# A change to a kernel

A Trainium2 kernel in raw Bass. Each change is traced through the code before it is run; then its result is given, and at the end why.

## The inputs

From the reference program:

~~~python
D_MODEL = 1024
BATCH = 1
SEQ = 256
DEPTH = 1
D_MIX = D_MODEL
D_A = D_MIX // 2
D_B = D_MIX - D_A
A_GROUPS = 8
A_GROUP_DIM = D_A // A_GROUPS
CHUNK = 128
B_HEADS = 8
HEAD_DIM = D_B // B_HEADS
DILATED_BRANCHES = ((128, 1), (512, 4), (2048, 16))
ROPE_THETA = 10000.0
D_IN = 2 * D_A + 3 * D_B
N_KEYS = 128
N_EXPERTS = N_KEYS * N_KEYS
PEER_HEADS = 8
PEER_TOPK = 16
D_KEY = 256
PEER_TOKEN_BLOCK = 128
EPS = 1e-6
DEPTH_2 = 2
CHUNK_2 = 64
QBLOCK = 128
HEAD_DIM_2 = 64
HEADS_A = 8
HEADS_B = 8
WIDTH_A = HEADS_A * HEAD_DIM_2
WIDTH_B = HEADS_B * HEAD_DIM_2
D_MIX_2 = WIDTH_A + WIDTH_B
IDX_HEADS = 8
IDX_DIM = 64
TOPK_MAX = 256
N_BUCKETS = 32
MAX_DISTANCE = 128
ALPHA = (2.0 * DEPTH_2) ** 0.25
DN_BETA = (8.0 * DEPTH_2) ** -0.25
LN_EPS = 1e-5
SPLIT_SIZES = (WIDTH_A, WIDTH_A, WIDTH_A, WIDTH_A,
               WIDTH_B, WIDTH_B, WIDTH_B, WIDTH_B,
               IDX_HEADS * IDX_DIM, IDX_DIM, IDX_HEADS)
N_IN = int(sum(SPLIT_SIZES))
def setup_inputs(seed=0):
    out = dict(first_inputs(seed))
    for name, value in second_inputs(seed + 1).items():
        if name != "x":
            out[name + "_2"] = value
    return out
def setup_inputs(seed=0):
    import zlib
    import numpy as np
    out = dict(_drawn_inputs(seed))
    spreads = {}
    factors = {'ln_v_g': 3.63,
     'ln_v_b': 3.498,
     'b_spatial': 3.227,
     'out_norm_a_g': 3.397,
     'out_norm_b_g': 3.49,
     'norm2_g': 3.085,
     'final_norm_g': 2.819,
     'rel_bias_2': 6.848}
    for name, (base, spread) in spreads.items():
        noise = np.random.default_rng([zlib.crc32(name.encode()), seed]).standard_normal(out[name].shape)
        drawn = base * np.exp(spread * noise) if base else spread * noise
        out[name] = __import__('jax').numpy.asarray(drawn.astype(out[name].dtype))
    for name, factor in factors.items():
        out[name] = (out[name] * factor).astype(out[name].dtype)
    return out
~~~

## The kernel

This version passes the check below. Parts that the changes do not touch are left out, as marked.

~~~python
import math
from contextlib import ExitStack
import numpy as np
import concourse.bass as bass
from concourse import mybir
F32 = mybir.dt.float32
F32R = mybir.dt.float32r
F16 = mybir.dt.float16
U32 = mybir.dt.uint32
ALU = mybir.AluOpType
ACT = mybir.ActivationFunctionType
AX = mybir.AxisListType
P = 128
T = 256
NB = T // P
D = 1024
# ... lines 17 to 19 left out
NK = 128
TOPK = 16
LAYERS = 2
EPS = 1e-6
# ... lines 24 to 28 left out
SLOTS = 3
UNIT = 1024
TD = 224
# ... lines 32 to 39 stand in the diff
DOWN_TURNS = 20
GATE_PARTS = 2
GATE_SCALE = 2.0 ** 14
# ... lines 43 to 49 left out
def constants():
# ... lines 51 to 56 left out
    rows = lambda a: a.reshape(NB, P, -1).transpose(1, 0, 2).reshape(P, -1)
# ... lines 58 to 62 left out
    parts["iota"] = np.tile(np.arange(P), (P, 1))
# ... lines 64 to 83 left out
    return where, np.concatenate([np.asarray(a, np.float32) for a in parts.values()], 1)
EARLY = 2 * NB * HD + NB * T + SPAN
U_IN = 0
U_OUT = U_IN + 20
U_QUERY = U_OUT + 8
U_PEER1 = U_QUERY + 16
U_AMID = U_PEER1 + U_AHEAD
U_DOWN = U_PEER1 + NK
U_LAYER = U_DOWN + NK
UNITS_PER_LAYER = 9 * 4 + 1 + 8
U_KI = [U_LAYER + layer * UNITS_PER_LAYER + 4 for layer in range(LAYERS)]
TURN_AT = 6 * DOWN_TURNS + 2
# ... lines 96 to 107 stand in the diff
def first_plan():
    before = {3: [("relative", 0)], 10: [("turned", 0)], 11: [("scores", 0)], 13: [("scores", 1), ("exps", 0)],
              15: [("probs", 0), ("exps", 1)], 16: [("values", 0), ("moments_v", 0)],
# ... lines 111 to 122 left out
LAYER_GROUPS = ["qI", "kI", "qA", "kA", "qB", "kB", "vB", "vA", "gA", "gB"]
def layer_plan():
    before = {6: [("turn_w", 0)], 7: [("index", 0), ("top", 0)], 9: [("index", 1)], 10: [("bias", 0)],
              14: [("stick_z", 0)], 15: [("stick_z", 1)], 16: [("top", 1), ("stick_exp", 0)], 17: [("stick_exp", 1)],
              18: [("stick_ln", 0)], 19: [("stick_ln", 1)],
              20: [("stick_sp", 0), ("stick_sp", 1)], 21: [("tail", 0)], 22: [("tail", 1)],
              23: [("tail_exp", 0), ("scores", 0)], 24: [("tail_exp", 1)], 25: [("exps", 0)],
              27: [("probs", 0), ("bias", 1)], 28: [("values", 0)], 29: [("scores", 1)],
# ... lines 131 to 138 left out
def amid_after(quad):
    if quad == QUADS - 1:
        return AMID - 1
    j = quad - FIRST_AMID
    return j if 0 <= j < AMID - 1 else None
def finished_before(quad):
# ... lines 145 to 162 stand in the diff
    if g < G_QUERY:
        return U_OUT + 4 * (g - G_OUT + 1)
    if g < G_LAYER:
        return U_QUERY + 4 * (g - G_QUERY + 1)
    layer, j = divmod(g - G_LAYER, G_PER_LAYER)
# ... lines 168 to 174 stand in the diff
        sb = lambda name, shape, dt=F32: ctx.enter_context(nc.sbuf_tensor(name, shape, dt))
        psum = lambda name, shape: ctx.enter_context(nc.psum_tensor(name, shape, F32))
        sem = lambda name: ctx.enter_context(nc.semaphore(name))
# ... lines 178 to 181 left out
        flat = sb("H", [P, NK * T])
        H = flat[:, 0:NK * TD].rearrange("p (a t) -> p a t", t=TD)
# ... lines 184 to 189 left out
        ident, iota, suffix, ones = const("ident"), const("iota"), const("suffix"), const("ones")
# ... lines 191 to 194 left out
        X = sb("X", [P, NB, D])
# ... lines 196 to 199 left out
        RB = sb("RB", [P, T])
# ... lines 201 to 204 left out
        ring = sb("ring", [P, SLOTS, UNIT])
        ringh = sb("ringh", [P, SLOTS, UNIT], F32R)
        ringl = sb("ringl", [P, SLOTS, UNIT], F32R)
        stat = sb("stat", [P, NB, 16])
# ... lines 209 to 220 left out
        GP = sb("GP", [P, GATE_PARTS, T], F16)
        ln_eps = sb("ln_eps", [P, 1])
        at = [0]
        def place(n):
            v = flat[:, at[0]:at[0] + n]
            at[0] += n
            assert at[0] <= NK * T
            return v
        XN = place(2048).rearrange("p (b d) -> p b d", b=NB)
# ... lines 230 to 258 left out
        IXF = place(512).rearrange("p (b n k) -> p b n k", b=NB, n=2 * NH)
        SC = place(256).rearrange("p (b h k) -> p b h k", b=NB, h=NH)
        CI = place(256).bitcast(U32).rearrange("p (b h k) -> p b h k", b=NB, h=NH)
        CH = IX.rearrange("p b (a h) k -> p a b h k", a=2)
        PICK = place(768).rearrange("p (a b n) -> p a b n", a=3, b=NB)
        CWK = QT.rearrange("p n t -> p (n t)").rearrange("p (b h k) -> p b h k", b=NB, h=NH)
# ... lines 265 to 276 stand in the diff
        KW, KD = place(256), PICKT[:, 2, :]
        TM = [place(1024).rearrange("p (b d) -> p b d", b=NB) for _ in range(4)]
        VAT, GAT, VBT, GBT = TM
        Z = place(3072).rearrange("p (h q) -> p h q", h=NH)
        SP_ = place(3072).rearrange("p (h q) -> p h q", h=NH)
# ... lines 282 to 290 left out
        W4 = psum("W4", [P, 4, 512])
# ... lines 292 to 297 left out
        A8 = A4[:, :, :].rearrange("p b (c t) -> p (b c) t", c=2)
# ... lines 299 to 301 left out
        slot_in = [sem(f"slot_in{n}") for n in range(SLOTS)]
        unit_used = sem("unit_used")
# ... lines 304 to 316 left out
        gmax_ready, gexp_done, pick_ready, pickT_done, pickT_ready = (sem(n) for n in (
            "gmax_ready", "gexp_done", "pick_ready", "pickT_done", "pickT_ready"))
        u_gelu = sem("u_gelu")
        hot_ready, gate_done, gate_act, gate_dve = sem("hot_ready"), sem("gate_done"), sem("gate_act"), sem("gate_dve")
# ... lines 321 to 328 stand in the diff
        r_ready, rb_done, rb_ready, x_back = sem("r_ready"), sem("rb_done"), sem("rb_ready"), sem("x_back")
        end_turned, end_kept = sem("end_turned"), sem("end_kept")
        rel_done, rel_out = sem("rel_done"), sem("rel_out")
# ... lines 332 to 339 left out
        hi_done, lo_done, tr_lo = sem("hi_done"), sem("lo_done"), sem("tr_lo")
# ... lines 341 to 348 left out
        def _(sp):
            unit = [0]
            def load(src):
                u = unit[0]
                if u >= SLOTS:
                    sp.wait_ge(lo_done, u - SLOTS + 1)
# ... lines 355 to 394 left out
            for tb in range(NB):
                for half in range(2):
                    c = slice(half * 512, (half + 1) * 512)
                    sp.wait_ge(layer_x, 2 * NB * (LAYERS - 1) + 2 * tb + half + 1)
                    sp.dma_start(out[0, tb * P:(tb + 1) * P, c], X[:, tb, c]).then_inc(x_done, 16)
            sp.wait_ge(x_done, 16 * 2 * NB)
        @block.gpsimd
        def _(pool):
            pool.memset(zeros[:], 0.0).then_inc(zero_ready, 1)
            pool.memset(ln_eps[:], LN_EPS).then_inc(eps_set, 1)
            pool.dma_start(gain[:, 0:3, :].rearrange("p a c -> p (a c)"), cols).then_inc(small_in[1], 16)
            pool.dma_start(w_idx[:, :, :, :].rearrange("p l c n -> p (l c n)"), w2_wi).then_inc(late_in, 16)
            pool.dma_start(relb[0:BUCKETS, :], rel_bias).then_inc(late_in, 16)
            def split_low(u):
                slot = u % SLOTS
                pool.wait_ge(hi_done, u + 1)
                pool.tensor_tensor(ringl[:, slot, :], ring[:, slot, :], ringh[:, slot, :].bitcast(F32), ALU.subtract)\
                    .then_inc(lo_done, 1)
            for u in range(U_PEER1):
                split_low(u)
                if u == 0:
                    pool.dma_start(cst_early, consts[:, 0:EARLY]).then_inc(small_in[0], 16)
                if u == SLOTS - 1:
                    pool.dma_start(LV, rows[:, 0:1024]).then_inc(small_in[2], 16)
                    pool.dma_start(bias_s[:], bsT).then_inc(small_in[3], 16)
                if u == 2 * SLOTS:
                    pool.dma_start(WST.rearrange("p g q -> p (g q)"), wsT).then_inc(wst_in, 16)
                    pool.dma_start(keysT.rearrange("p a k -> p (a k)"), skT).then_inc(wst_in, 16)
# ... lines 423 to 433 stand in the diff
                if u == 4 * SLOTS:
# ... lines 435 to 473 stand in the diff
            pool.dma_start(LNW, lng2[0]).then_inc(ln_in, 16)
            pool.wait_ge(lo_done, U_LAYER + SLOTS - 1)
            split_low(U_LAYER + SLOTS - 1)
            pool.wait_ge(skew_out, 16)
            pool.dma_start(BT, bass.AP(skewed.tensor, T - P - 1, [[TABLE, P], [SPAN, NH], [1, 3 * P]])).then_inc(bias_in, 16)
# ... lines 479 to 487 left out
        def _(pe):
            unit = [0]
            grp = [0]
            def used(ins):
                ins.then_inc(unit_used, 1)
# ... lines 493 to 705 left out
            def ahead(i, s):
                pe.wait_ge(lo_done, SLOTS * i + (U_PEER1 + s + 1))
                pe.wait_ge(u_gelu, SLOTS * i + (s + 1))
                up((U_PEER1 + s) % SLOTS, s)
# ... lines 710 to 722 left out
            for q in range(QUADS):
# ... lines 724 to 735 left out
                if j is not None:
                    if j == 0:
                        pe.wait_ge(u_gelu, SLOTS + U_AHEAD)
                    pe.wait_ge(lo_done, U_AMID + j + 1)
# ... lines 740 to 742 left out
            pe.wait_ge(lo_done, U_DOWN + 1)
            pe.wait_ge(hl_done, 1)
            down(U_DOWN % SLOTS, 0, first=True)
            pe.wait_ge(lo_done, U_DOWN + 2)
            pe.wait_ge(hl_done, 2)
            down((U_DOWN + 1) % SLOTS, 1)
            with pe.Fori(0, DOWN_TURNS) as i:
                for n in range(2, 8):
                    pe.wait_ge(lo_done, 6 * i + (U_DOWN + n + 1))
                    pe.wait_ge(hl_done, 6 * i + (n + 1))
                    down((U_DOWN + n) % SLOTS, n % 2)
            for n in range(6 * DOWN_TURNS + 2, NK):
                pe.wait_ge(lo_done, U_DOWN + n + 1)
                pe.wait_ge(hl_done, n + 1)
                down((U_DOWN + n) % SLOTS, n % 2, final=n == NK - 1)
                if n == TURN_AT:
                    pe.wait_ge(x_in, 32)
                    for c in range(KC):
                        for tb in range(NB):
# ... lines 762 to 768 stand in the diff
            unit[0] = U_LAYER
            grp[0] = G_LAYER
# ... lines 771 to 935 left out
        def _(act):
            steps = [0]
            squares = [0]
            def step(ins):
                ins.then_inc(act_step, 1)
                steps[0] += 1
                act.wait_ge(act_step, steps[0])
            def rms(tb, src, junk, width, slot):
                step(act.activation(junk, src, ACT.Square, accum_out=stat[:, tb, slot:slot + 1]))
                step(act.activation(stat[:, tb, slot + 1:slot + 2], stat[:, tb, slot:slot + 1], ACT.Copy,
                                    scale=1.0 / width, bias=EPS))
# ... lines 947 to 964 left out
            def transposed_high(n, g, chunks=range(KC), seen=0):
                for at, c in enumerate(chunks, seen):
                    act.wait_ge(tr_done, KC // 2 * n + at // 2 + 1)
                    scale = 1.0 if g is None else gain[:, g, c:c + 1]
# ... lines 969 to 980 left out
            for step_name, arg in first_plan():
# ... lines 982 to 1001 left out
                elif step_name == "exps":
                    act.wait_ge(att_max, arg + 1)
                    for h in range(NH):
                        sm = (SM, SM1)[arg][:, h, :]
                        last = act.activation(sm, sm, ACT.Exp, bias=nmax[:, arg, h:h + 1],
                                              accum_out=lsum[:, arg, h:h + 1])
# ... lines 1008 to 1031 left out
            for tb in range(NB):
# ... lines 1033 to 1036 left out
                act.activation(stat[:, tb, 7:8], stat[:, tb, 0:1], ACT.Copy, scale=1.0 / D, bias=EPS).then_inc(half_sq, 1)
# ... lines 1038 to 1041 left out
                act.activation(stat[:, tb, 2:3], stat[:, tb, 1:2], ACT.Sqrt).then_inc(sqrt_done, 1)
            split_high(U_QUERY + SLOTS)
            act.wait_ge(kept, NB)
            act.dma_start(x_kept.rearrange("(b p) d -> p b d", p=P), X[:]).then_inc(x_saved, 16)
# ... lines 1046 to 1051 left out
            split_high(U_PEER1 + SLOTS)
            for tb in range(NB):
                act.wait_ge(keys_done, tb + 1)
                act.activation(SS[:, tb, 0:8, :].rearrange("p n k -> p (n k)"),
# ... lines 1056 to 1082 stand in the diff
            act.wait_ge(end_turned, 1)
            act.activation(gain[:, 3, :], A8[:, 4, 0:KC], ACT.Copy).then_inc(end_kept, 1)
            act.wait_ge(rest_in, 16)
            act.wait_ge(pickT_ready, 1)
            act.activation(IOTA, iota, ACT.Copy).then_inc(iota_set, 1)
            def last_hots(quad):
# ... lines 1089 to 1092 left out
                act.wait_ge(hot_abs, (4 - HOTS_BY_VECTOR) * (quad + 1))
                hot = FIRST_HOT[:, quad % 2, HOTS_BY_VECTOR:4, :]
                act.activation(hot, hot, ACT.Relu, scale=-1.0, bias=1.0).then_inc(hot_act, 1)
            def copy_gates(quad):
                c = U_AHEAD + finished_before(quad)
                act.wait_ge(gate_dve, quad + 3)
                act.activation(H[:, c:NK, 4 * quad:4 * quad + 4],
                               W4[:, quad % 2, :].rearrange("p (t e) -> p e t", t=4)[:, c:NK, :],
                               ACT.Copy, scale=1.0 / GATE_SCALE).then_inc(gate_act, 1)
            act.nop().then_inc(gate_act, 2)
            act.wait_ge(x_saved, 16)
            def column_high(col, part):
                act.wait_ge(h_final, col + 1)
                act.activation(HP[:, part, TD:2 * TD], H[:, bass.ds(col, 1), :].rearrange("p a t -> p (a t)"), ACT.Copy)\
                    .then_inc(hh_done, 1)
            def next_high(unit, slot_count, slot):
# ... lines 1109 to 1130 stand in the diff
                j = amid_after(q)
                if j is not None:
                    gated = gated_before(j)
                    act.wait_ge(unit_used, U_AMID + j + 1)
                    if j >= 2:
                        act.wait_ge(col_done, j - 1)
# ... lines 1137 to 1146 stand in the diff
                    u = U_DOWN + n + SLOTS
                    act.wait_ge(unit_used, 6 * i + (U_DOWN + n + 1))
                    column_high(6 * i + (n + 2), n % 2)
                    next_high(6 * i + (U_DOWN + n + 1), 32 * i + 16 * (u // SLOTS + 1), u % SLOTS)
            step(act.activation(primer[:, 0:1], zeros[:, 0:1], ACT.Sqrt))
            for n in range(6 * DOWN_TURNS, NK - 1):
                u = U_DOWN + n + SLOTS
                act.wait_ge(unit_used, U_DOWN + n + 1)
                if n == TURN_AT:
                    act.wait_ge(hl_done, -(-KC * T // TD))
# ... lines 1157 to 1162 left out
            for p in range(KC // 2 + 1):
                if p < KC // 2 - 1:
                    act.wait_ge(pair_done, p + 1)
                elif p == KC // 2 - 1:
                    act.wait_ge(unit_used, U_LAYER)
                for c in FIRST_CHUNKS[2 * p:2 * p + 2]:
                    act.activation(XTF[:, c, 0:TD], DOWN[c][:, 0:TD], ACT.Copy).then_inc(xt_kept, 1)
# ... lines 1170 to 1179 left out
            for layer in range(LAYERS):
# ... lines 1181 to 1185 left out
                for step_name, arg in layer_plan():
# ... lines 1187 to 1194 left out
                    elif step_name == "out":
# ... lines 1196 to 1209 left out
                        else:
                            for tb in range(NB):
                                scale = 1.0 if layer else stat[:, tb, 3:4]
# ... lines 1213 to 1232 left out
                    elif step_name == "exps":
                        keys = P * (arg + 1)
                        act.wait_ge(att_max, r + 1)
                        for h in range(NH):
                            last = act.activation(SM[:, h, 0:keys], SM[:, h, 0:keys], ACT.Exp, bias=nmax[:, 0, h:h + 1],
                                                  accum_out=lsum[:, 0, h:h + 1])
# ... lines 1239 to 1249 left out
                for tb in range(NB):
                    split_high(U_LAYER + UNITS_PER_LAYER * (layer + 1) + more * 2 * tb)
                    act.wait_ge(mean_out, NB * layer + tb + 1)
                    step(act.activation(MIX[:, tb, :], X[:, tb, :], ACT.Square, bias=stat[:, tb, 10:11],
                                        accum_out=stat[:, tb, 4:5]))
# ... lines 1255 to 1258 left out
        def _(dve):
            steps = [0]
            roots = [0]
            def step(ins):
                ins.then_inc(dve_step, 1)
                steps[0] += 1
                dve.wait_ge(dve_step, steps[0])
# ... lines 1266 to 1270 left out
            def transposed_low(n, g, chunks=range(KC)):
                for at, c in enumerate(chunks):
                    dve.wait_ge(tr_act, high_seen[0] + 2 * (at // 2) + 2)
                    scale = 1.0 if g is None else gain[:, g, c:c + 1]
# ... lines 1275 to 1290 left out
            for step_name, arg in first_plan():
                if step_name == "out" and FIRST_GROUPS[arg] in "qk":
                    dve.wait_ge(small_in[0], 16)
                    dve.wait_ge(unit_used, units_through(arg))
                    for tb in range(NB):
                        src = A4[:, 2 * (arg % 2) + tb, :].rearrange("p (h e c) -> p h e c", h=NH, e=2)
# ... lines 1297 to 1375 left out
            for tb in range(NB):
                for half in range(2):
                    g = G_OUT + half
                    if tb:
                        dve.wait_ge(unit_used, U_OUT + OUT_ORDER.index((half, 1)) + 1)
# ... lines 1381 to 1386 left out
                dve.scalar_tensor_tensor(out=stat[:, tb, 1:2], in0=stat[:, tb, 4:5], scalar=1.0 / D, in1=stat[:, tb, 7:8],
                                         op0=ALU.mult, op1=ALU.add).then_inc(mean_in, 1)
                if tb:
                    dve.wait_ge(grp_free[G_OUT % 2], 2 * (G_OUT // 2 + 1))
                    dve.wait_ge(grp_free[(G_OUT + 1) % 2], 2 * ((G_OUT + 1) // 2 + 1))
                    dve.nop().then_inc(kept, NB)
# ... lines 1393 to 1401 stand in the diff
                dve.tensor_copy(QT[:, 4 * n + 2:4 * n + 4, :], A8[:, 4 * (g % 2) + 2:4 * (g % 2) + 4, :])\
                    .then_inc(grp_free[g % 2], 1)
            for tb in range(NB):
# ... lines 1405 to 1411 stand in the diff
                for k in range(n):
                    last = dve.max(values(k)[:, 0:8], src(k))
                step(last)
                for k in range(n):
                    dve.max_index(indices(k)[:, 0:8], values(k)[:, 0:8], src(k))
                for k in range(n):
                    last = dve.match_replace(work(k), values(k)[:, 0:8], src(k), -GONE)
                step(last)
                for k in range(n):
                    last = dve.max(values(k)[:, 8:16], work(k))
                step(last)
# ... lines 1423 to 1429 stand in the diff
                pairs = V16[:, tb, :, :].rearrange("p (h a) k -> p h a k", a=2)
                step(dve.tensor_copy(SECOND, pairs[:, :, 1, :]))
                step(dve.tensor_tensor(CAND[:, tb, :, :].rearrange("p h (i j) -> p h i j", i=TOPK),
                                       pairs[:, :, 0, :].unsqueeze(3).broadcast_to([P, NH, TOPK, TOPK]),
                                       SECOND.unsqueeze(2).broadcast_to([P, NH, TOPK, TOPK]), ALU.add))
                top16(lambda n: SC[:, tb, n, :], lambda n: CI[:, tb, n, :], lambda n: CAND[:, tb, n, :],
                      lambda n: CWK[:, tb, n, :], NH)
                dve.tensor_tensor(PICK[:, 2, tb, :].rearrange("p (h k) -> p h k", h=NH), SC[:, tb, :, :],
                                  SC[:, tb, :, 0:1].broadcast_to([P, NH, TOPK]), ALU.subtract).then_inc(gmax_ready, 1)
# ... lines 1439 to 1442 left out
                for a in range(2):
                    step(dve.tensor_tensor(EQ, CF[:, a, tb, :, :].unsqueeze(3).broadcast_to([P, NH, TOPK, TOPK]),
                                           iota[:, 0:TOPK].unsqueeze(1).unsqueeze(1).broadcast_to([P, NH, TOPK, TOPK]),
# ... lines 1446 to 1487 stand in the diff
                first, s = 4 * quad, quad % 2
                for n in range(4):
                    tt = slice(first + n, first + n + 1)
                    dve.scalar_tensor_tensor(out=GATED_HOT[:, s, n, :, :],
                                             in0=IOTA.unsqueeze(1).broadcast_to([P, GATE_PARTS, P]), scalar=PICKT[:, 1, tt],
# ... lines 1493 to 1498 left out
            def apply_gates(quad):
                c = U_AHEAD + finished_before(quad)
                if c > U_AHEAD:
                    dve.wait_ge(col_done, c - U_AHEAD)
                h = H[:, 0:c, 4 * quad:4 * quad + 4]
                dve.scalar_tensor_tensor(out=h, in0=W4[:, quad % 2, :].rearrange("p (t e) -> p e t", t=4)[:, 0:c, :],
                                         scalar=1.0 / GATE_SCALE, in1=h, op0=ALU.mult, op1=ALU.mult).then_inc(gate_dve, 1)
            def finish_amid(j):
                col, gated = U_AHEAD + j, gated_before(j)
# ... lines 1508 to 1517 left out
            dve.wait_ge(u_gelu, SLOTS + U_AHEAD)
            for q in range(QUADS):
                dve.wait_ge(gate_done, q + 1)
                apply_gates(q)
                if q + 2 < QUADS:
# ... lines 1523 to 1534 stand in the diff
                    .then_inc(lo_done, 1)
            def column_low(col, part):
                dve.wait_ge(hh_done, col + 1)
                dve.tensor_tensor(HP[:, part, 0:TD], H[:, col, :], HP[:, part, TD:2 * TD].bitcast(F32), ALU.subtract)\
# ... lines 1539 to 1547 stand in the diff
                        .then_inc(gath_used, 1)
            dve.wait_ge(gate_dve, 2 + QUADS)
            dve.wait_ge(col_done, AMID - 1)
            dve.nop().then_inc(h_final, NK - 1)
# ... lines 1552 to 1555 left out
            dve.nop().then_inc(h_final, 1)
            dve.wait_ge(lo_done, U_DOWN + SLOTS)
# ... lines 1558 to 1591 left out
            for layer in range(LAYERS):
# ... lines 1593 to 1596 left out
                for step_name, arg in layer_plan():
# ... lines 1598 to 1629 left out
                    elif step_name == "top":
                        sco = SCO[:, :, 0:keys]
                        for k in range(N_PICK):
                            src, dst = sco[:, (k + 1) % 2, :], sco[:, k % 2, :]
# ... lines 1634 to 1689 left out
                    elif step_name in ("gate_a", "gate_b"):
                        if step_name == "gate_a":
                            dve.wait_ge(stick_out, NB * (layer + 1))
                            g, gate, c = g0 + LAYER_GROUPS.index("gA"), GAT, slice(0, 512)
                        else:
                            dve.wait_ge(att_out, NB * (layer + 2))
                            g, gate, c = g0 + LAYER_GROUPS.index("gB"), GBT, slice(512, 1024)
# ... lines 1697 to 1704 left out
                def add_half(tb, half):
                    g = g0 + 10 + half
                    c = slice(half * 512, (half + 1) * 512)
                    dve.scalar_tensor_tensor(out=X[:, tb, c], in0=X[:, tb, c], scalar=ALPHA,
                                             in1=A4[:, 2 * (g % 2) + tb, :], op0=ALU.mult, op1=ALU.add,
                                             accum_out=stat[:, tb, 8 + half:9 + half]).then_inc(grp_free[g % 2], 1)
                for tb in range(NB):
                    add_half(tb, 0)
                for tb in range(NB):
# ... lines 1714 to 1728 left out
                    for half in range(2):
                        c = slice(half * 512, (half + 1) * 512)
                        dve.scalar_tensor_tensor(out=X[:, tb, c], in0=XN[:, tb, c], scalar=stat[:, tb, 6:7], in1=LNB[:, c],
                                                 op0=ALU.mult, op1=ALU.add).then_inc(layer_x, 1)
def _groups(w, n):
    return w.reshape(4, 2, P, n, 512).transpose(3, 0, 2, 1, 4).reshape(n, 4, P, UNIT)
def kernel(**inputs):
# ... lines 1736 to 1741 left out
    w2 = a["w_in_2"]
    starts = [4096, 0, 512, 2048, 2560, 3072, 1024, 1536, 3584]
    host = {
        "x": a["x"],
# ... lines 1746 to 1753 stand in the diff
        "w_in": _groups(a["w_in"][0], 5),
# ... lines 1755 to 1761 stand in the diff
                            for w in w2]),
        "w2_wi": _np.stack([w[:, 4672:4680].reshape(KC, P, NH).transpose(1, 0, 2) for w in w2], 1).reshape(P, -1),
        "w_out2": _np.stack([_groups(w, 2) for w in a["w_out_2"]]),
        "lng2": _np.broadcast_to(_np.concatenate([a["ln_g_2"], a["ln_b_2"]], 1)[:, None, :], (LAYERS, P, 2 * D)),
# ... lines 1766 to 1779 left out
~~~

## The check

Each version is built for the chip and then run in the instruction-level simulator with its race detector on. The run must end, and the outputs must be finite and agree with the reference within bounds. A version can fail by a data race, a semaphore race, a deadlock, NaN or inf, wrong values, a read of memory that it has not written, or a refusal by the build. The simulator fills memory that was never written with NaN and refuses most reads of bytes that still belong to an earlier tile.

## Change 1, to the kernel above

~~~diff
--- before.py
+++ after.py
@@ -32,8 +32,9 @@
 TS = T - TD
 HP_END = 2 * TD + TS
 U_AHEAD = 75
-BEFORE_PICKS = 39
-LOWS_BY_POOL = 42
+BEFORE_PICKS = 45
+LOWS_BEFORE_PICKS = 60
+STAGE = 15
 QUADS = TD // 4
 AMID = NK - U_AHEAD
 FIRST_AMID = 1
@@ -96,12 +97,10 @@
 FOLD_AT = TURN_AT + 2
 FIRST_CHUNKS = [4, 5, 6, 7, 0, 1, 2, 3]
 FIRST_COLUMN = [7, 6, 0, 1, 3, 5, 2, 4]
-PICK_ORDER = (1, 0)
 GROUPS = P // TS
 GATHERS = NK // GROUPS
 GATHER_SLOTS = 3
-DOTS_AT_ONCE = 3
-DOTS_AHEAD = DOTS_AT_ONCE + (U_AHEAD - LOWS_BY_POOL) // 2
+FIRST_ADDED = 26
 G_OUT, G_QUERY, G_LAYER, G_PER_LAYER = 5, 7, 11, 12
 FIRST_GROUPS = ["q", "k", "v", "v_a", "u_a"]
 FIRST_COLUMNS = (2, 3, 4, 1, 0)
@@ -145,18 +144,9 @@
     return min(max(0, quad - FIRST_AMID - 1), AMID - 1)
 def gated_before(j):
     return TD if j == AMID - 1 else 4 * min(FIRST_AMID + j + 2, QUADS)
-def dot_after(quad):
-    k, r = divmod(quad - 2, 4)
-    return DOTS_AHEAD + k if r == 0 and k >= 0 and DOTS_AHEAD + k < GATHERS else None
-def gathered_after(n):
-    if n < 2:
-        return DOTS_AHEAD + n + 1
-    k, r = divmod(n - 6, 4)
-    g = DOTS_AHEAD + GATHER_SLOTS + k
-    return g if r == 0 and k >= 0 and g < GATHERS + GATHER_SLOTS else None
 def added_after(col):
-    k, r = divmod(col, 3)
-    return GATHERS + k if r == 2 and k < GATHERS else None
+    k, r = divmod(col - FIRST_ADDED, 3)
+    return k if r == 0 and 0 <= k < GATHERS else None
 def units_through(g):
     if g < G_OUT:
         return U_IN + 4 * (g + 1)
@@ -168,7 +158,7 @@
     return U_LAYER + layer * UNITS_PER_LAYER + (4 if j == 0 else 4 * j + 1)
 def seat(h):
     return (h % 2) * (NH // 2) + h // 2
-def program(nc, x, consts, cols, rows, wsT, bsT, skT, w_in, w_out, w_query, exp_u, exp_u_rows, exp_v, w2, w2_ki, w2_wi, w_out2,
+def program(nc, x, consts, cols, rows, wsT, bsT, skT, w_in, w_out, w_query, exp_u, exp_v, w2, w2_ki, w2_wi, w_out2,
             lng2, rel_bias, scratch, skewed, x_kept, out):
     where, _ = constants()
     with ExitStack() as ctx:
@@ -265,12 +255,12 @@
         assert at[0] <= NK * TD
         at[0] = NK * TD
         GATHERED = [place(D) for _ in range(GATHER_SLOTS)]
-        XB = place(D)
-        ACC = XB
-        GAIN_ROW = GATHERED[0]
-        E = GATHERED[2].bitcast(U32)[:, 0:P]
-        IDX = RB[:, 0:32].bitcast(U32)
-        ZD, GQ, GA, SEL = (RB[:, 32 * n:32 * n + 32] for n in range(1, 5))
+        ACC = place(D)
+        TAIL = ACC[:, 0:2 * STAGE * TS].rearrange("p (s c t) -> p s c t", s=2, c=STAGE)
+        EF, E = GATHERED[1][:, 0:P], GATHERED[2].bitcast(U32)[:, 0:2 * P].rearrange("p (a n) -> p a n", a=2)
+        IDX = RB[:, 0:64].bitcast(U32).rearrange("p (a n) -> p a n", a=2)
+        ZD, GQ, GA, SEL = (RB[:, 32 * n:32 * n + 32] for n in range(2, 6))
+        tail_h = nc.dram_tensor("tail_h", (P, NK * TS), F32, kind="Internal").ap()
         at[0] = shared_end
         FT = [place(1024).rearrange("p (c t) -> p c t", c=4) for _ in range(5)]
         QIT, QAT, KAT, QBT, KBT = FT
@@ -321,8 +311,8 @@
         hot_act, hot_abs = sem("hot_act"), sem("hot_abs")
         col_done = sem("col_done")
         h_final, xt_kept, v_done, v_back, end_gain = (sem(n) for n in ("h_final", "xt_kept", "v_done", "v_back", "end_gain"))
-        row_in, xb_set, xb_in, idx_set, idx_in, gq_in, zd_gelu = (sem(n) for n in (
-            "row_in", "xb_set", "xb_in", "idx_set", "idx_in", "gq_in", "zd_gelu"))
+        idx_set, idx_in, gq_in, tail_set, tail_out, zd_in = (sem(n) for n in (
+            "idx_set", "idx_in", "gq_in", "tail_set", "tail_out", "zd_in"))
         gath_in = [sem(f"gath_in{n}") for n in range(GATHER_SLOTS)]
         gath_used = sem("gath_used")
         r1_ready, pair_done = sem("r1_ready"), sem("pair_done")
@@ -423,11 +413,6 @@
                     pool.dma_start(GF[:], bass.AP(rows.tensor, D, [[P, KC], [1, P]])).then_inc(end_gain, 16)
                 if u == 3 * SLOTS:
                     pool.dma_start(cst[:, P:], consts[:, EARLY + P:]).then_inc(rest_in, 16)
-                    pool.dma_start(GAIN_ROW[P - TS:P, :], rows[P - TS:P, 2048:3072]).then_inc(row_in, 16)
-                if u == U_QUERY + 2 * SLOTS:
-                    pool.wait_ge(xb_set, 1)
-                    for q in range(GROUPS - 1):
-                        pool.dma_start(XB[q * TS:(q + 1) * TS, :], XB[P - TS:P, :]).then_inc(xb_in, 16)
                 if u == SLOTS:
                     pool.wait_ge(rel_out, 1)
                     pool.dma_start(scratch, relrow[0:NH, :]).then_inc(bias_out, 16)
@@ -435,39 +420,31 @@
                     pool.wait_ge(bias_out, 16)
                     pool.dma_start(bass.AP(skewed.tensor, 0, [[TABLE + 1, P], [1, TABLE]]),
                                    bass.AP(scratch.tensor, 0, [[0, P], [1, TABLE]])).then_inc(skew_out, 16)
-            def gather(g):
-                if g >= GATHER_SLOTS:
-                    pool.wait_ge(gath_used, g - GATHER_SLOTS + 1)
-                table = exp_u_rows if g < GATHERS else exp_v.rearrange("a b d -> (a b) d")
-                j = g % GATHERS
-                pool.indirect_dma_start(GATHERED[g % GATHER_SLOTS], None, table,
-                                        bass.IndirectOffsetOnAxis(IDX[:, j:j + 1], axis=0))\
-                    .then_inc(gath_in[g % GATHER_SLOTS], 16)
-            for u in range(U_PEER1, U_PEER1 + LOWS_BY_POOL):
+            for u in range(U_PEER1, U_PEER1 + LOWS_BEFORE_PICKS):
                 split_low(u)
-                if u == U_PEER1 + LOWS_BY_POOL - 12:
-                    pool.wait_ge(idx_set, 1)
-                    for q in range(GROUPS):
-                        pool.dma_start(IDX[q * TS:(q + 1) * TS, :], E[P - TS:P, q * GATHERS:(q + 1) * GATHERS])\
-                            .then_inc(idx_in, 16)
-                if u == U_PEER1 + LOWS_BY_POOL - 8:
-                    pool.wait_ge(idx_in, 16 * GROUPS)
-                    pool.wait_ge(xb_in, 16 * (GROUPS - 1))
-                    for g in range(GATHER_SLOTS):
-                        gather(g)
+            pool.wait_ge(idx_set, 1)
+            for q in range(GROUPS):
+                pool.dma_start(IDX[q * TS:(q + 1) * TS, :, :], E[P - TS:P, :, q * GATHERS:(q + 1) * GATHERS]).then_inc(idx_in, 16)
             pool.wait_ge(pick_ready, NB)
             for q in range(GROUPS):
                 pool.dma_start(GQ[q * TS:(q + 1) * TS, :], PICK[P - TS:P, 2, 1, q * GATHERS:(q + 1) * GATHERS])\
                     .then_inc(gq_in, 16)
-            for g in range(GATHER_SLOTS, DOTS_AHEAD + 1):
+            for u in range(U_PEER1 + LOWS_BEFORE_PICKS, U_DOWN + SLOTS):
+                split_low(u)
+            def gather(g):
+                if g >= GATHER_SLOTS:
+                    pool.wait_ge(gath_used, g - GATHER_SLOTS + 1)
+                pool.indirect_dma_start(GATHERED[g % GATHER_SLOTS], None, exp_v.rearrange("a b d -> (a b) d"),
+                                        bass.IndirectOffsetOnAxis(IDX[:, 0, g:g + 1], axis=0))\
+                    .then_inc(gath_in[g % GATHER_SLOTS], 16)
+            pool.wait_ge(idx_in, 16 * GROUPS)
+            for g in range(GATHER_SLOTS):
                 gather(g)
-            pool.wait_ge(lo_done, U_AMID)
-            for u in range(U_AMID, U_DOWN + SLOTS):
-                split_low(u)
-                g = gathered_after(u - U_AMID)
-                if g is not None:
-                    gather(g)
-            for g in range(GATHERS + GATHER_SLOTS, 2 * GATHERS):
+            pool.wait_ge(tail_out, 16 * -(-NK // STAGE))
+            for g in range(GATHERS):
+                pool.indirect_dma_start(ZD[:, g:g + 1], None, bass.AP(tail_h.tensor, 0, [[1, P * NK * TS], [1, 1]]),
+                                        bass.IndirectOffsetOnAxis(IDX[:, 1, g:g + 1], axis=0)).then_inc(zd_in, 16)
+            for g in range(GATHER_SLOTS, GATHERS):
                 gather(g)
             pool.wait_ge(unit_used, U_LAYER)
             pool.dma_start(FG, rows[:, 1024:2048]).then_inc(ln_in, 16)
@@ -762,7 +739,7 @@
                             pe.matmul(DOWN[c][:, TD + tb * P:TD + (tb + 1) * P], X[:, tb, c * P:(c + 1) * P], ident,
                                       start=False, stop=False, skip_group_check=True)
                 if n == FOLD_AT:
-                    pe.wait_ge(gath_used, 2 * GATHERS)
+                    pe.wait_ge(gath_used, GATHERS)
                     for c in range(KC):
                         pe.matmul(DOWN[c][:, 2 * TD:HP_END], ACC[:, c * P:(c + 1) * P], SEL, start=False, stop=False,
                                   skip_group_check=True)
@@ -1056,27 +1033,38 @@
                                (W4, A4)[tb][:, 0:2, :].rearrange("p a b -> p (a b)"), ACT.Copy).then_inc(keys_act, 1)
             act.nop().then_inc(u_gelu, SLOTS)
             step(act.activation(primer[:, 0:1], zeros[:, 0:1], ACT.Gelu_apprx_tanh))
-            def ahead_high(i, col):
-                u = U_PEER1 + col
-                act.wait_ge(slot_in[u % SLOTS], 16 * i + 16 * (u // SLOTS + 2))
+            def ahead_high(col):
+                u = U_PEER1 + col + SLOTS
+                act.wait_ge(slot_in[u % SLOTS], 16 * (u // SLOTS + 1))
                 act.activation(ringh[:, u % SLOTS, :], ring[:, u % SLOTS, :], ACT.Copy).then_inc(hi_done, 1)
-            def ahead_gelu(i, col):
-                act.activation(H[:, bass.ds(SLOTS * i + col, 1), :].rearrange("p a t -> p (a t)"), W4[:, col % SLOTS, 0:TD],
-                               ACT.Gelu_apprx_tanh).then_inc(u_gelu, 1)
-            def ahead(i, col):
-                act.wait_ge(unit_used, SLOTS * i + (U_PEER1 + col + 1))
-                ahead_high(i, col)
-                ahead_gelu(i, col)
+            def tail_gelu(col, src):
+                n, c = divmod(col, STAGE)
+                if c == 0 and n >= 2:
+                    act.wait_ge(tail_out, 16 * (n - 1))
+                act.activation(TAIL[:, n % 2, c, :], src[:, TD:T], ACT.Gelu_apprx_tanh).then_inc(tail_set, 1)
+            def keep_tail(n):
+                cols = min(STAGE, NK - n * STAGE)
+                act.wait_ge(tail_set, n * STAGE + cols)
+                act.dma_start(tail_h[:, n * STAGE * TS:(n * STAGE + cols) * TS],
+                              TAIL[:, n % 2, 0:cols, :].rearrange("p c t -> p (c t)")).then_inc(tail_out, 16)
+            def ahead_gelu(col):
+                act.activation(H[:, col, :], W4[:, col % SLOTS, 0:TD], ACT.Gelu_apprx_tanh)
+                tail_gelu(col, W4[:, col % SLOTS, :])
+                act.nop().then_inc(u_gelu, 1)
+            def ahead(col):
+                act.wait_ge(unit_used, U_PEER1 + col + 1)
+                ahead_high(col)
+                if col and col % STAGE == 0:
+                    keep_tail(col // STAGE - 1)
+                ahead_gelu(col)
             act.activation(HP[:, :, 2 * TD:HP_END], zeros[:, 0:TS].unsqueeze(1).broadcast_to([P, 2, TS]), ACT.Copy)
-            with act.Fori(0, BEFORE_PICKS // SLOTS) as i:
-                for s in range(SLOTS):
-                    ahead(i, s)
-            for n, tb in enumerate(PICK_ORDER):
-                act.wait_ge(gmax_ready, n + 1)
+            for col in range(BEFORE_PICKS):
+                ahead(col)
+            for tb in range(NB):
+                act.wait_ge(gmax_ready, tb + 1)
                 act.activation(PICK[:, 2, tb, :], PICK[:, 2, tb, :], ACT.Exp).then_inc(gexp_done, 1)
-            with act.Fori(0, (U_AHEAD - BEFORE_PICKS) // SLOTS - 1) as i:
-                for s in range(SLOTS):
-                    ahead(i, BEFORE_PICKS + s)
+            for col in range(BEFORE_PICKS, U_AHEAD - SLOTS):
+                ahead(col)
             act.wait_ge(pickT_done, 1)
             act.activation(PICKT[:, 0:2, :].rearrange("p a t -> p (a t)"), A8[:, 0:2, :].rearrange("p a t -> p (a t)"), ACT.Copy)\
                 .then_inc(pickT_ready, 1)
@@ -1109,22 +1097,19 @@
                 act.wait_ge(unit_used, unit)
                 act.wait_ge(slot_in[slot], slot_count)
                 act.activation(ringh[:, slot, :], ring[:, slot, :], ACT.Copy).then_inc(hi_done, 1)
-            ahead(0, U_AHEAD - 3)
+            ahead(U_AHEAD - 3)
             last_hots(0)
-            ahead(0, U_AHEAD - 2)
+            ahead(U_AHEAD - 2)
             last_hots(1)
             act.wait_ge(unit_used, U_PEER1 + U_AHEAD)
-            ahead_gelu(0, U_AHEAD - 1)
-            ahead_high(0, U_AHEAD - 1)
+            ahead_gelu(U_AHEAD - 1)
+            ahead_high(U_AHEAD - 1)
             act.wait_ge(gq_in, 16 * GROUPS)
             for q in range(QUADS):
                 act.wait_ge(gate_done, q + 1)
                 if q + 2 < QUADS:
                     last_hots(q + 2)
                 copy_gates(q)
-                if q == QUADS - 4:
-                    act.wait_ge(gath_used, GATHERS)
-                    act.activation(ZD, ZD, ACT.Gelu_apprx_tanh).then_inc(zd_gelu, 1)
                 if q == QUADS - 1:
                     column_high(0, 0)
                     column_high(1, 1)
@@ -1137,10 +1122,14 @@
                     if gated < TD:
                         act.activation(H[:, U_AHEAD + j, gated:TD], W4[:, 2 + j % 2, gated:TD], ACT.Gelu_apprx_tanh)\
                             .then_inc(rest_gelu, 1)
+                    if (U_AHEAD + j) % STAGE == 0:
+                        keep_tail((U_AHEAD + j) // STAGE - 1)
+                    tail_gelu(U_AHEAD + j, W4[:, 2 + j % 2, :])
                     act.activation(TG[:, j % 2, 0:gated], W4[:, 2 + j % 2, 0:gated], ACT.Gelu_apprx_tanh)\
                         .then_inc(amid_gelu, 1)
                     u = U_AMID + j + SLOTS
                     next_high(u - SLOTS + 1, 16 * (u // SLOTS + 1), u % SLOTS)
+            keep_tail(NK // STAGE)
             act.dma_start(X[:], x_kept.rearrange("(b p) d -> p b d", p=P)).then_inc(x_in, 16)
             with act.Fori(0, DOWN_TURNS) as i:
                 for n in range(6):
@@ -1393,9 +1382,6 @@
                 r = inverse_root(tb, 0)
                 dve.tensor_scalar(XN[:, tb, :], X[:, tb, :], r, None, ALU.mult).then_inc(rows_ready, 1)
             transposed_low(3, 1)
-            dve.wait_ge(row_in, 16)
-            dve.tensor_tensor(XB[P - TS:P, :], XN[P - TS:P, 1, :], GAIN_ROW[P - TS:P, :], ALU.mult).then_inc(xb_set, 1)
-            dve.tensor_reduce(SEL, ident.rearrange("p (q i) -> p i q", q=GROUPS), AX.X, ALU.add)
             for n in range(4):
                 g = G_QUERY + n
                 dve.wait_ge(unit_used, units_through(g))
@@ -1405,7 +1391,11 @@
                 dve.wait_ge(keys_done, tb + 1)
                 dve.tensor_copy(SS[:, tb, 8:16, :].rearrange("p n k -> p (n k)"),
                                 (W4, A4)[tb][:, 2:4, :].rearrange("p a b -> p (a b)")).then_inc(keys_dve, 1)
+            dve.tensor_reduce(SEL, ident.rearrange("p (q i) -> p i q", q=GROUPS), AX.X, ALU.add)
             dve.wait_ge(rest_in, 16)
+            step(dve.scalar_tensor_tensor(out=EF, in0=ident, scalar=1.0, in1=iota, op0=ALU.mult, op1=ALU.mult,
+                                          accum_out=stat[:, 0, 15:16]))
+            step(dve.tensor_scalar(stat[:, 0, 15:16], stat[:, 0, 15:16], -float(P - TS), None, ALU.add))
             dve.wait_ge(keys_act, NB)
             dve.wait_ge(keys_dve, NB)
             def top16(values, indices, src, work, n):
@@ -1423,7 +1413,7 @@
                 for k in range(n):
                     last = dve.max_index(indices(k)[:, 8:16], values(k)[:, 8:16], work(k))
                 step(last)
-            for tb in PICK_ORDER:
+            for tb in range(NB):
                 top16(lambda n: V16[:, tb, n, :], lambda n: IX[:, tb, n, :], lambda n: SS[:, tb, n, :],
                       lambda n: WK[:, tb, n, :], 2 * NH)
                 dve.tensor_copy(IXF[:, tb, :, :], IX[:, tb, :, :])
@@ -1446,42 +1436,25 @@
                                            ALU.is_equal))
                     step(dve.tensor_tensor(EQ, EQ, idx[:, :, a, :].unsqueeze(2).broadcast_to([P, NH, TOPK, TOPK]), ALU.mult))
                     step(dve.tensor_reduce(PICK[:, a, tb, :], EQ.rearrange("p h k j -> p (h k) j"), AX.X, ALU.add))
-                if tb:
-                    dve.scalar_tensor_tensor(out=E[P - TS:P, :], in0=PICK[P - TS:P, 0, tb, :], scalar=float(NK),
-                                             in1=PICK[P - TS:P, 1, tb, :], op0=ALU.mult, op1=ALU.add).then_inc(idx_set, 1)
-            def dot(g):
-                dve.wait_ge(gath_in[g % GATHER_SLOTS], 16 * (g // GATHER_SLOTS + 1))
-                rows_in = GATHERED[g % GATHER_SLOTS]
-                dve.scalar_tensor_tensor(out=rows_in, in0=rows_in, scalar=1.0, in1=XB, op0=ALU.mult, op1=ALU.mult,
-                                         accum_out=ZD[:, g:g + 1]).then_inc(gath_used, 1)
-            dve.wait_ge(xb_in, 16 * (GROUPS - 1))
-            for g in range(DOTS_AT_ONCE):
-                dot(g)
-            for n, tb in enumerate(PICK_ORDER):
-                dve.wait_ge(gexp_done, n + 1)
+            mine = slice(P - TS, P)
+            step(dve.scalar_tensor_tensor(out=EF[mine, :], in0=PICK[mine, 0, 1, :], scalar=float(NK), in1=PICK[mine, 1, 1, :],
+                                          op0=ALU.mult, op1=ALU.add))
+            dve.tensor_copy(E[mine, 0, :], EF[mine, :])
+            dve.tensor_scalar(E[mine, 1, :], EF[mine, :], float(TS), stat[mine, 0, 15:16], ALU.mult, ALU.add).then_inc(idx_set, 1)
+            for tb in range(NB):
+                dve.wait_ge(gexp_done, tb + 1)
                 gk = PICK[:, 2, tb, :].rearrange("p (h k) -> p h k", h=NH)
                 step(dve.tensor_reduce(gs[:, tb, 0, :], gk, AX.X, ALU.add))
                 step(dve.reciprocal(gs[:, tb, 1, :], gs[:, tb, 0, :]))
                 dve.tensor_tensor(gk, gk, gs[:, tb, 1, :].unsqueeze(2).broadcast_to([P, NH, TOPK]), ALU.mult)\
                     .then_inc(pick_ready, 1)
-            def gates_split():
-                dve.wait_ge(pickT_done, 1)
-                for a in range(GATE_PARTS):
-                    scale = 1.0 if a else GATE_SCALE
-                    step(dve.tensor_scalar(GP[:, a, :], A8[:, 2, :], scale, None, ALU.mult))
-                    if a + 1 < GATE_PARTS:
-                        step(dve.scalar_tensor_tensor(out=A8[:, 2, :], in0=A8[:, 2, :], scalar=scale, in1=GP[:, a, :],
-                                                      op0=ALU.mult, op1=ALU.subtract))
-            dve.wait_ge(lo_done, U_PEER1 + LOWS_BY_POOL)
-            for u in range(U_PEER1 + LOWS_BY_POOL, U_AMID):
-                dve.wait_ge(hi_done, u + 1)
-                dve.tensor_tensor(ringl[:, u % SLOTS, :], ring[:, u % SLOTS, :], ringh[:, u % SLOTS, :].bitcast(F32),
-                                  ALU.subtract).then_inc(lo_done, 1)
-                n = u - U_PEER1 - LOWS_BY_POOL
-                if n % 2:
-                    dot(DOTS_AT_ONCE + n // 2)
-                if u == U_AMID - SLOTS:
-                    gates_split()
+            dve.wait_ge(pickT_done, 1)
+            for a in range(GATE_PARTS):
+                scale = 1.0 if a else GATE_SCALE
+                step(dve.tensor_scalar(GP[:, a, :], A8[:, 2, :], scale, None, ALU.mult))
+                if a + 1 < GATE_PARTS:
+                    step(dve.scalar_tensor_tensor(out=A8[:, 2, :], in0=A8[:, 2, :], scalar=scale, in1=GP[:, a, :],
+                                                  op0=ALU.mult, op1=ALU.subtract))
             dve.wait_ge(pickT_ready, 1)
             dve.nop().then_inc(gate_dve, 2)
             def hots(quad):
@@ -1523,12 +1496,6 @@
                     hots(q + 2)
                 if FIRST_AMID < q < FIRST_AMID + AMID:
                     finish_amid(q - FIRST_AMID - 1)
-                if dot_after(q) is not None:
-                    dot(dot_after(q))
-                if q == QUADS - 2:
-                    dve.wait_ge(zd_gelu, 1)
-                    dve.wait_ge(gq_in, 16 * GROUPS)
-                    dve.tensor_tensor(GA, ZD, GQ, ALU.mult)
             def next_low(unit, slot):
                 dve.wait_ge(hi_done, unit)
                 dve.tensor_tensor(ringl[:, slot, :], ring[:, slot, :], ringh[:, slot, :].bitcast(F32), ALU.subtract)\
@@ -1539,9 +1506,14 @@
                     .then_inc(hl_done, 1)
             def add_gathered(g):
                 dve.wait_ge(gath_in[g % GATHER_SLOTS], 16 * (g // GATHER_SLOTS + 1))
-                dve.wait_ge(gath_used, g)
-                rows_in, gate = GATHERED[g % GATHER_SLOTS], GA[:, g - GATHERS:g - GATHERS + 1]
-                if g == GATHERS:
+                rows_in, gate = GATHERED[g % GATHER_SLOTS], GA[:, g:g + 1]
+                if g == 0:
+                    dve.wait_ge(gq_in, 16 * GROUPS)
+                    dve.wait_ge(zd_in, 16 * GATHERS)
+                    step(dve.tensor_tensor(GA, ZD, GQ, ALU.mult))
+                else:
+                    dve.wait_ge(gath_used, g)
+                if g == 0:
                     dve.tensor_scalar(ACC, rows_in, gate, None, ALU.mult).then_inc(gath_used, 1)
                 else:
                     dve.scalar_tensor_tensor(out=ACC, in0=rows_in, scalar=gate, in1=ACC, op0=ALU.mult, op1=ALU.add)\
@@ -1746,8 +1718,7 @@
         "consts": constants()[1],
         "cols": _np.concatenate([columns(a["norm1_g"][0]), columns(a["norm2_g"][0]),
                                  columns(_np.concatenate([a["out_norm_a_g"][0], a["out_norm_b_g"][0]]))], 1),
-        "rows": _np.broadcast_to(_np.concatenate([a["ln_v_g"][0], a["ln_v_b"][0], a["final_norm_g"], a["norm2_g"][0]]),
-                                 (P, 3072)),
+        "rows": _np.broadcast_to(_np.concatenate([a["ln_v_g"][0], a["ln_v_b"][0], a["final_norm_g"]]), (P, 2048)),
         "wsT": a["w_spatial"][0].transpose(2, 0, 1).reshape(P, NH * P),
         "bsT": a["b_spatial"][0].T,
         "skT": a["sub_keys"][0].transpose(2, 0, 1).reshape(P, 2 * NK),
@@ -1755,7 +1726,6 @@
         "w_out": _groups(a["w_out"][0], 2),
         "w_query": _groups(a["w_query"][0], 4),
         "exp_u": a["expert_u"][0].reshape(NK, NK, KC, P).transpose(1, 3, 2, 0).reshape(NK, P, KC * P),
-        "exp_u_rows": a["expert_u"][0],
         "exp_v": a["expert_v"][0].reshape(NK, NK, D),
         "w2": _np.stack([_groups(_np.concatenate([w[:, s:s + 512] for s in starts], 1), 9) for w in w2]),
         "w2_ki": _np.stack([_np.concatenate([w[:, 4608:4672]] * 2, 1).reshape(KC, P, P).transpose(1, 0, 2).reshape(P, UNIT)
~~~

### Trace

1. Hunks in order.
 - Constants: BEFORE_PICKS goes 39 to 45; LOWS_BEFORE_PICKS = 60, STAGE = 15 and FIRST_ADDED = 26 are new; PICK_ORDER and the DOTS constants go.
 - Helpers: `dot_after` and `gathered_after` go; `added_after` counts from 26.
 - Arguments: `exp_u_rows` and the fourth block of `rows` go.
 - Buffers: ACC, TAIL (in ACC), EF, E, IDX, ZD/GQ/GA/SEL in RB, and DRAM `tail_h`.
 - Semaphores: tail_set, tail_out and zd_in come; row_in, xb_set, xb_in and zd_gelu go.
 - Pool: all low splits below U_DOWN+SLOTS, the index DMAs, 32 one-word gathers and 32 row gathers.
 - PE: FOLD_AT waits `gath_used >= GATHERS`.
 - ACT: unrolled columns, `tail_gelu`, `keep_tail`, and a nop that raises u_gelu.
 - DVE: SEL moves; EF, stat column 15 and E are computed; dots and low splits go; `add_gathered` computes GA.
 - Host: arrays dropped to match.

2. Space. TS = 32, so GROUPS = 4 and GATHERS = 32. The offset starts at 128*224 = 28672; three GATHERED take 3072 and ACC 1024, ending at 32768 = NK*T, so the assert holds. TAIL takes 2*15*32 = 960 of 1024 words. RB slices end at 192 of 256. E takes 256 words of GATHERED[2]. This closes.

3. Indices. `exp_u` is transposed so that the unit is the second key and the output partition the first. `tail_h` at partition p, column c, token t is p*4096 + c*32 + t, which equals 32*e + t for e = 128*p + c. E[:, 1] is EF*32 plus stat column 15. That statistic is the row sum of ident*iota, the partition number, less 96, giving t = 0..31 on partitions 96..127. The largest value, 524287, is below 2^24, so fp32 is exact. The index closes.

4. Are E and EF safe from the gathers that overwrite GATHERED? The pool runs `pool.wait_ge(idx_in, 16 * GROUPS)` before gather 0, and idx_in follows idx_set, raised by DVE's last E write. EF's writes pass through `step`. Closed.

5. Pool against ACT: can 60 lows deadlock? ACT's 45 columns supply highs up to unit U_PEER1+47. The pool blocks at U_PEER1+48 while ACT waits for gmax_ready, which DVE raises without any printed wait on the pool's lows. ACT then runs on and column 56 supplies the 60th high. Next the pool waits for idx_set and pick_ready, which need gexp_done from ACT, already issued. The pool then covers the rest to U_DOWN+3, which DVE formerly shared. No cycle appears in the printed lines.

6. `ahead_high(col)`: u = U_PEER1+col+3 with count 16*(u//3+1). The old form used u0//3+2 with u0 = u-3, the same number. Closed.

7. Do the 45 columns written before the picks reach live pick buffers? Columns 39..44 are words 8736..10079 of flat; the layout lines 230 to 258 are left out, so this stays undecided. Whether `up` writes columns TD:T of W4 is also in left-out lines.

8. keep_tail counts. Columns 15, 30, 45, 60 send stages 0..3; j = 0, 15, 30, 45 send 4..7; the closing call sends stage 8 with 8 columns. That makes nine DMAs, and the pool waits for 16*9. The total agrees.

9. Reuse of the two TAIL halves. At column 30 the order is `keep_tail(1)`, then `tail_gelu` with n = 2 and `act.wait_ge(tail_out, 16 * (n - 1))`, that is 16. DMAs 0 and 1 are both issued on tail_out by then, and `keep_tail(1)` waits only on tail_set. Can the 16 be met by a mixture? The Trainium skill's DMA page says that two DMAs in flight sharing one semaphore can fill the count between them, and completion is not FIFO per issuing engine. So a semaphore race is possible here, with TAIL half 0 possibly overwritten while DMA 0 reads it. Stages 3 to 8 repeat the form. The ring and gather slots have a semaphore each, so they lack this shape.

10. u_gelu. The old line put the increment on the activation that read W4: `.then_inc(u_gelu, 1)`. The new body is `act.activation(H[:, col, :], W4[:, col % SLOTS, 0:TD], ACT.Gelu_apprx_tanh)` with no increment, then `tail_gelu`, which raises tail_set, then `act.nop().then_inc(u_gelu, 1)`. Does anything hold the nop until the two activations end? No wait on tail_set stands between: `tail_gelu` waits only on tail_out, and only at c == 0 from n = 2, before its own activation. The Trainium skill's PSUM page says a nop is a sequencer instruction, that the sequencer waits only for dispatch of prior instructions, and that an increment on a trailing nop is no completion signal.

11. First trips. The opening nop sets u_gelu to 3. PE runs `pe.wait_ge(u_gelu, SLOTS * i + (s + 1))` before `up` into its W4 bank. Columns 0..2 need 1..3. Column 3 needs 4, which column 0's nop supplies while column 0's activations may still be reading W4 bank 0. PE's write to bank 0 for column 3 is therefore not ordered with the reads of W4[:, 0, 0:224] and [224:256]. Its other wait, lo_done for U_PEER1+4, comes from column 0's high copy of U_PEER1+3, issued before column 0's gelu, so it does not cover the reads.

12. Middle and last trips. Column 45 has the same shape. At column 74 `dve.wait_ge(u_gelu, SLOTS + U_AHEAD)` stands before `apply_gates` reads H[:, 0:c], so DVE may read column 74 before ACT's write lands. Other nops in the code, such as `dve.nop().then_inc(h_final, NK - 1)`, stand behind waits on gate_dve and col_done; this one stands behind none.

13. GA. It needs gq_in and zd_in at full counts, 64 and 512, and is computed through `step`; later adds wait `gath_used >= g`. FOLD_AT waits for 32. ACC's first write follows gathers, and TAIL's last DMA is finished because zd_in follows tail_out. Closed.

14. Weighing. The arithmetic and totals hold. Two ordering faults stand: the nop that signals W4 free, reached at column 3, and the tail_out count, reached at column 30. The first is earlier and recurs on later columns, so the forecast is an unordered PE write against an ACT read of a W4 bank, a data race. The semaphore race is second.

Verdict before the run: it fails with a data race (chance of passing: 17 in 100).

### Result

The version failed with a data race.

~~~text
PsumBankConflict: PSUM bank conflict (core 0): PE WRITE(W4) and the earlier Activation READ(W4) both use PSUM bank 0, partitions 0-31, and nothing orders them: the earlier instruction is Activation instruction #142 and engine PE is only synchronized with Activation instructions through #140.
Prior Instruction I-7487 : ACT Activation out=[dt.float32@H_set+31744:[[32768, 128], [1, 32]]] in=[dt.float32@W4_set+224:[[2048, 128], [1, 32]], 0, 1, 0] func=ActivationFunctionType.Gelu_apprx_tanh  update:S[tail_set]++1
Current Instruction I-2310 :  PE Matmult wait:S[u_gelu]>=R[PE_tmp_2307] out=[dt.float32@W4_set:[[2048, 128], [1, 256]]] in=[dt.float32r@XTh_set:[[2048, 128], [1, 256]], dt.float32r@ringh_set+2048:[[3072, 128], [1, 128]]] start_tensor_calc=True stop_tensor_calc=False tile_size=(128, 128) tile_position=(0, 0) 
~~~

## Trying a fix

Steps 10 and 11 found this: Activation #142 is `tail_gelu` reading W4_set+224 for column 0; PE, released by the nop's `u_gelu`, is synchronized only through #140. The final W4 reader must carry that increment. Step 9's `tail_out` race needs each stage DMA ordered after its predecessor.

~~~diff
--- before.py
+++ after.py
@@ -1040,16 +1040,15 @@
             def tail_gelu(col, src):
                 n, c = divmod(col, STAGE)
-                if c == 0 and n >= 2:
-                    act.wait_ge(tail_out, 16 * (n - 1))
                 act.activation(TAIL[:, n % 2, c, :], src[:, TD:T], ACT.Gelu_apprx_tanh).then_inc(tail_set, 1)
             def keep_tail(n):
                 cols = min(STAGE, NK - n * STAGE)
                 act.wait_ge(tail_set, n * STAGE + cols)
+                if n:
+                    act.wait_ge(tail_out, 16 * n)
                 act.dma_start(tail_h[:, n * STAGE * TS:(n * STAGE + cols) * TS],
                               TAIL[:, n % 2, 0:cols, :].rearrange("p c t -> p (c t)")).then_inc(tail_out, 16)
             def ahead_gelu(col):
-                act.activation(H[:, col, :], W4[:, col % SLOTS, 0:TD], ACT.Gelu_apprx_tanh)
                 tail_gelu(col, W4[:, col % SLOTS, :])
-                act.nop().then_inc(u_gelu, 1)
+                act.activation(H[:, col, :], W4[:, col % SLOTS, 0:TD], ACT.Gelu_apprx_tanh).then_inc(u_gelu, 1)
             def ahead(col):
                 act.wait_ge(unit_used, U_PEER1 + col + 1)
~~~

The last W4 read, which also writes H, now raises `u_gelu`, covering the earlier tail read in ACT's order. Before DMA n, ACT waits for 16*n, so DMAs 0 to n-1 have landed and stage n+1 may reuse its half; the total stays 144. No cycle appears, since DMAs wait on nothing later. The main risk is step 7's undecided overlap of columns 39 to 44 with pick buffers, followed by other hidden faults. Chance of passing: 72 in 100.

The patched version passed the check.

The run confirms that the patched version passes as a whole, though it was not run on a chip. The moved increment cures the reported race. The `tail_out` hunk was not tested alone, and "needs" is too strong there: a semaphore per TAIL half would also do. "Must" is too strong for the increment as well: a wait for the column's own `tail_set` increment before the nop would also order both reads. The `tail_out` hunk gives up having two stage DMAs in flight at once. That the activation belongs to column 0 is likely; columns 30 and 60 fit the same address and bank.

## Why change 1 failed

The deciding rule is the one step 10 takes from the Trainium skill's PSUM page: a completion signal belongs on the producing engine instruction, because a trailing nop can fire while that instruction is in flight. Before the change the increment stood on the one activation that read W4. A run on a chip could go wrong: where the write and the read overlap in time, that page reports PSUM_COLLISION and wrong data for colliding reads.

The trace in hindsight. Steps 10 and 11 decided it. One detail of step 5 is false: in the printed lines DVE raises idx_set before its wait on gexp_done, so only pick_ready needs gexp_done; the step's conclusion stands. Step 12 says too much of the other nops: of the printed ones, only those on `h_final` stand behind waits on gate_dve and col_done.

The message settles step 7's doubt about columns TD:T: the matmul's output is `[1, 256]`, so it writes them. Step 7's layout question rested on left-out lines; the patched version keeps BEFORE_PICKS = 45, and the check finds no fault there.

Step 9's second fault was never reported by a run. It is real by the order of the code: DMA 1's increment was ordered neither after the wait for 16 nor after DMA 0's increments. In the patched version `act.wait_ge(tail_out, 16 * n)` stands before DMA n, so each later increment is ordered after that wait. Step 12's early DVE read of column 74 was not reported either; it goes with the moved increment.

To carry over. When a change moves a completion signal off an engine instruction, check that it sits on a compute instruction of that engine no earlier than the last one that it vouches for, on a drain behind them, or on a nop that stands behind a drain or a wait that covers that last instruction.
